# A change to a kernel

A Trainium2 kernel in Tile. Each change is traced through the code before it is run; then its result is given, and at the end why.

## The inputs

From the reference program:

~~~python
D_MODEL = 2048
BATCH = 1
SEQ = 256
DEPTH = 1
EPS = 1e-6
HEAD_DIM = 128
GLA_HEADS = 4
GLA_DK = 64
GLA_DV = 128
GLA_GATE_RANK = 16
GLA_TAU = 16.0
GLA_CHUNK = 64
DIL_HEADS = 12
DIL_PATTERNS = ((128, 1), (512, 4), (2048, 16))
ROPE_THETA = 500000.0
ROPE_DIM = HEAD_DIM // 4
MASK_VALUE = -1e30
PEER_HEADS = 8
PEER_NKEYS = 128
PEER_NEXPERTS = PEER_NKEYS * PEER_NKEYS
PEER_QDIM = 256
PEER_TOPK = 16
PEER_TOKEN_BLOCK = 128
GLA_QK_W = GLA_HEADS * GLA_DK
GLA_V_W = GLA_HEADS * GLA_DV
DIL_W = DIL_HEADS * HEAD_DIM
MIX_W = GLA_V_W + DIL_W
IN_SPLITS = (GLA_QK_W, GLA_QK_W, GLA_V_W, GLA_GATE_RANK, GLA_GATE_RANK, GLA_V_W, DIL_W, DIL_W, DIL_W)
IN_W = sum(IN_SPLITS)
MEM_LEN = 256
MIX_W_2 = D_MODEL
LRU_W = MIX_W_2 // 4
LRU_BLOCKS = 4
LRU_CONV = 4
LRU_C = 8.0
ML_W = 3 * MIX_W_2 // 8
ML_HEADS = 4
ML_DH = ML_W // ML_HEADS
ML_QKV_BLOCK = 4
ML_CONV = 4
ML_CHUNK = 128
MO_W = MIX_W_2 - LRU_W - ML_W
MO_HEADS = 6
MO_DH = MO_W // MO_HEADS
MOBA_BLOCK = 256
XA_DH = 128
def setup_inputs(seed=0):
    out = dict(first_inputs(seed))
    for name, value in second_inputs(seed + 1).items():
        if name != "x":
            out[name + "_2"] = value
    return out
def setup_inputs(seed=0):
    import zlib
    import numpy as np
    out = dict(_drawn_inputs(seed))
    spreads = {}
    factors = {'gla_bias_f': 2.737,
     'gla_out_g': 3.418,
     'q_norm_g': 5.546,
     'k_norm_g': 5.154,
     'mix_norm_g_2': 2.759,
     'lru_conv_b_2': 2.798,
     'lru_ba_2': 23.104,
     'lru_bx_2': 8.0,
     'ml_conv_b_2': 5.744,
     'ml_bi_2': 64.0,
     'ml_norm_g_2': 8.0,
     'xa_norm_g_2': 8.0,
     'mem_norm_g_2': 8.0,
     'final_norm_g_2': 7.48}
    for name, (base, spread) in spreads.items():
        noise = np.random.default_rng([zlib.crc32(name.encode()), seed]).standard_normal(out[name].shape)
        drawn = base * np.exp(spread * noise) if base else spread * noise
        out[name] = jnp.asarray(drawn.astype(out[name].dtype))
    for name, factor in factors.items():
        out[name] = (out[name] * factor).astype(out[name].dtype)
    return out
~~~

## The kernel

This version passes the check below. Parts that the changes do not touch are left out, as marked.

~~~python
import math
from contextlib import ExitStack
import numpy as np
import concourse.bass as bass
import concourse.tile as tile
from concourse import mybir
F32 = mybir.dt.float32
F32R = mybir.dt.float32r
BF = mybir.dt.bfloat16
I32 = mybir.dt.int32
U32 = mybir.dt.uint32
AF = mybir.ActivationFunctionType
OP = mybir.AluOpType
AX = mybir.AxisListType.X
PSUM = bass.MemoryType.PSUM
DRAM = bass.MemoryType.DRAM
P = 128
T = 256
D = 2048
KT = 16
EPS = 1e-6
LN_EPS = 1e-5
BIG = 1e30
# ... lines 24 to 33 left out
def _tok(w, cols):
    out = []
    for c0, n in cols:
        k = w.shape[0] // P
        out.append(w[:, c0:c0 + n].reshape(k // 4, 4, P, n).transpose(0, 2, 1, 3).reshape(-1))
    return np.concatenate(out)
def _feat(w, cols):
    out = []
    for c0, n in cols:
        out.append(w[:, c0:c0 + n].reshape(2, 8, P, n).transpose(0, 2, 1, 3).reshape(-1))
    return np.concatenate(out)
def _col(v, n):
    return np.ascontiguousarray(v.reshape(n, P).T)
# ... lines 47 to 123 left out
def _slopes(n):
    def pow2(m):
        st = 2.0 ** (-8.0 / m)
        return [st ** (j + 1) for j in range(m)]
    if math.log2(n).is_integer():
        return pow2(n)
    c = 2 ** int(math.floor(math.log2(n)))
    return pow2(c) + pow2(2 * c)[0::2][:n - c]
class K:
    def __init__(self, nc, tc, A, out, dbg=None, upto=9):
        self.nc, self.tc, self.A, self.out, self.dbg = nc, tc, A, out, dbg or {}
        with ExitStack() as ctx:
            self.ctx = ctx
            e = ctx.enter_context
            self.cp = e(tc.tile_pool(name="cp", bufs=1))
            self.at = e(tc.tile_pool(name="at", bufs=2))
            self.wp = e(tc.tile_pool(name="wp", bufs=2))
            self.sm = e(tc.tile_pool(name="sm", bufs=4))
            self.pg = e(tc.tile_pool(name="pg", bufs=4, space=PSUM))
            self.pt = e(tc.tile_pool(name="pt", bufs=4, space=PSUM))
# ... lines 144 to 150 left out
    def pool(self, name, side=None):
        return self.tc.tile_pool(name=name, bufs=1, side=side, reuse_waits="tile")
    def nm(self, s):
        self.uid += 1
        return f"{s}_{self.uid}"
    def tile(self, pool, shape, tag, dt=F32, bufs=None):
        return pool.tile(shape, dt, tag=tag, name=self.nm(tag), bufs=bufs)
    def mm(self, out, l, r, start=True, stop=True, **kw):
        self.nc.tensor.matmul(out, l, r, start=start, stop=stop, **kw)
    def tr(self, out, in_):
        self.nc.tensor.transpose(out, in_, self.ident)
    def ps(self, shape):
        t = self.tile(self.pt, [P, 512], "t")
        n = int(np.prod(shape[1:]))
        v = t[:shape[0], :n]
        if len(shape) == 3:
            v = v.rearrange("p (a b) -> p a b", a=shape[1])
        elif len(shape) == 4:
            v = v.rearrange("p (a b c) -> p a b c", a=shape[1], b=shape[2])
        return v
    def dump(self, name, ap, dst=None):
        if name in self.dbg:
            self.nc.sync.dma_start(self.dbg[name] if dst is None else dst(self.dbg[name]), ap)
    def const(self, name, shape=None, bc=False):
        src = self.A[name]
        if bc:
            t = self.tile(self.cp, [P, src.shape[1]], name)
            self.nc.sync.dma_start(t, src.to_broadcast([P, src.shape[1]]))
        else:
            t = self.tile(self.cp, list(src.shape), name)
            self.nc.sync.dma_start(t, src)
        return t
    def setup(self):
        self.n1 = self.const("n1")
        self.ones = self.tile(self.cp, [P, P], "ones")
        self.nc.gpsimd.memset(self.ones, 1.0)
    def rsq(self, dst, ss, scale, eps):
        v = self.nc.vector
        n = ss.shape[-1]
        a = self.tile(self.sm, [P, 32], "rq_a")[:, :n]
        b = self.tile(self.sm, [P, 32], "rq_b")[:, :n]
        y = self.tile(self.sm, [P, 32], "rq_y")[:, :n]
        v.tensor_scalar(a, ss, scale, eps, op0=OP.mult, op1=OP.add)
        v.tensor_scalar(y.bitcast(I32), a.bitcast(I32), -0.5, 1597463007.0, op0=OP.mult, op1=OP.add)
        for it in range(3):
            v.tensor_tensor(out=b, in0=y, in1=y, op=OP.mult)
            v.scalar_tensor_tensor(b, b, -0.5, a, op0=OP.mult, op1=OP.mult)
            v.scalar_tensor_tensor(dst if it == 2 else y, b, 1.5, y, op0=OP.add, op1=OP.mult)
    def wload(self, src, parts=1):
        nc = self.nc
        n = src.shape[-1]
        raw = self.tile(self.wp, [P, D], "raw", bufs=3)[:, :n]
        hi = self.tile(self.wp, [P, D], "hi", F32R)[:, :n]
        lo = self.tile(self.wp, [P, D], "lo", F32R)[:, :n]
        m = n // parts
        for i in range(parts):
            s = slice(i * m, (i + 1) * m)
            self.dma = nc.sync.dma_start(raw[:, s], src[:, s]).ins
            nc.scalar.activation(hi[:, s], raw[:, s], AF.Copy)
            nc.vector.tensor_tensor(out=lo[:, s], in0=raw[:, s], in1=hi[:, s].bitcast(F32), op=OP.subtract)
        return hi, lo
    def split(self, hi, lo, src, scale=None):
        nc = self.nc
        if scale is None:
            nc.scalar.activation(hi, src, AF.Copy)
            nc.vector.tensor_tensor(out=lo, in0=src, in1=hi.bitcast(F32), op=OP.subtract)
        else:
            nc.scalar.activation(hi, src, AF.Copy, scale=scale)
            nc.vector.scalar_tensor_tensor(lo, src, scale, hi.bitcast(F32), op0=OP.mult, op1=OP.subtract)
    def act_t(self, n=KT):
        hi = self.tile(self.at, [P, KT, T], "ath", F32R)
        lo = self.tile(self.at, [P, KT, T], "atl", F32R)
        return hi, lo
    def gemm_tok(self, xT, w, off, n, kt, evac, pre=None, post=None, first=1):
        xh, xl = xT
        pp = [self.tile(self.pg, [P, 512], "g")[:, :n] for _ in range(2)]
        for g in range(kt // 4):
            if pre is not None:
                pre(g)
            src = w[off:off + P * 4 * n].rearrange("(p f) -> p f", p=P)
            off += P * 4 * n
            hi, lo = self.wload(src, first if g == 0 else 1)
            hi = hi.rearrange("p (k n) -> p k n", k=4)
            lo = lo.rearrange("p (k n) -> p k n", k=4)
            for k in range(4):
                kk = 4 * g + k
                for tb in range(2):
                    s = slice(tb * P, (tb + 1) * P)
                    self.mm(pp[tb], xh[:, kk, s], hi[:, k, :], start=kk == 0, stop=False)
                    self.mm(pp[tb], xh[:, kk, s], lo[:, k, :], start=False, stop=False)
                    self.mm(pp[tb], xl[:, kk, s], hi[:, k, :], start=False, stop=kk == kt - 1)
        if post is not None:
            post(kt // 4)
        for tb in range(2):
            evac(tb, pp[tb])
        return off
    def gemm_feat(self, xT, w, off, evac):
        xh, xl = xT
        pp = [self.tile(self.pg, [P, 512], "g")[:, :T] for _ in range(2)]
        for g in range(2):
            src = w[off:off + P * D].rearrange("(p f) -> p f", p=P)
            off += P * D
            hi, lo = self.wload(src)
            hi = hi.rearrange("p (k n) -> p k n", k=8)
            lo = lo.rearrange("p (k n) -> p k n", k=8)
            for k in range(8):
                kk = 8 * g + k
                for j in range(2):
                    s = slice(j * P, (j + 1) * P)
                    self.mm(pp[j], hi[:, k, s], xh[:, kk, :], start=kk == 0, stop=False)
                    self.mm(pp[j], hi[:, k, s], xl[:, kk, :], start=False, stop=False)
                    self.mm(pp[j], lo[:, k, s], xh[:, kk, :], start=False, stop=kk == 15)
        for j in range(2):
            evac(j, pp[j])
        return off
    def rstd_in(self, src, pool, tags):
        s4 = self.tile(self.sm, [P, 2, 4], "s4")
        for tb in range(2):
            for c in range(4):
                tag, bufs = tags[c % len(tags)]
                t = self.tile(pool, [P, 512], tag, bufs=bufs)
                self.nc.sync.dma_start(t, src[tb * P:(tb + 1) * P, c * 512:(c + 1) * 512])
                self.nc.scalar.activation(t, t, AF.Square, accum_out=s4[:, tb, c:c + 1])
        return self.rstd_of(s4)
    def input_t(self, src, gain, g, hi, lo, pool, tag, bufs):
        t = self.tile(pool, [P, 4 * T], tag, bufs=bufs)
        self.nc.sync.dma_start(t, src[g].rearrange("p k t -> p (k t)"))
        for k in range(4):
            kk = 4 * g + k
            self.split(hi[:, kk, :], lo[:, kk, :], t[:, k * T:(k + 1) * T], gain[:, kk:kk + 1])
        return t
    def rbc(self, b, r, scale=None, tag="rbc"):
        p = self.ps([P, T])
        for tb in range(2):
            d = self.tile(self.sm, [P, P], "rdiag", bufs=1)
            self.nc.vector.tensor_scalar(d, self.ident, r[:, tb:tb + 1], scale, op0=OP.mult,
                                         **({} if scale is None else {"op1": OP.mult}))
            self.mm(p[:, tb * P:(tb + 1) * P], self.ones, d)
        o = self.tile(b, [P, T], tag, bufs=1)
        self.nc.scalar.copy(o, p)
        return o
    def to_t(self, c, gain, hi, lo):
        for k in range(4 * c, 4 * c + 4, 2):
            p = self.ps([P, 2, T])
            for i in range(2):
                for tb in range(2):
                    self.tr(p[:, i, tb * P:(tb + 1) * P], self.xt[:, tb, (k + i) * P:(k + i + 1) * P])
            for i in range(2):
                self.split(hi[:, k + i, :], lo[:, k + i, :], p[:, i, :], gain[:, k + i:k + i + 1])
    def add_x(self, tb, c, p, s4):
        x = self.xt[:, tb, c * 512:(c + 1) * 512]
        self.nc.vector.tensor_tensor(out=x, in0=x, in1=p, op=OP.add)
        j = self.tile(self.sm, [P, 512], "sqj", bufs=2)
        self.nc.scalar.activation(j, x, AF.Square, accum_out=s4[:, tb, c:c + 1])
    def rstd_of(self, s4):
        ss = self.tile(self.sm, [P, 2], "ss")
        self.nc.vector.tensor_reduce(ss, s4, axis=AX, op=OP.add)
        r = self.tile(self.sm, [P, 2], "rstd")
        self.rsq(r, ss, 1.0 / D, EPS)
        return r
    def residual(self, w, xT, kt, gain=None, post=None):
        s4 = self.tile(self.sm, [P, 2, 4], "s4")
        nxt = self.act_t() if gain is not None else None
        off = 0
        for c in range(4):
            def evac(tb, p):
                self.add_x(tb, c, p, s4)
                if post is not None:
                    post(tb, c)
            off = self.gemm_tok(xT, w, off, 512, kt, evac)
            if gain is not None:
                self.to_t(c, gain, *nxt)
        return self.rstd_of(s4), nxt
    def block1(self):
        nc, A = self.nc, self.A
        v, sc, gp = nc.vector, nc.scalar, nc.gpsimd
        ctx = ExitStack()
        xT = self.act_t()
        mT = self.act_t()
        gpool = ExitStack()
        b = gpool.enter_context(self.pool("gla", "right"))
        b1 = ctx.enter_context(self.pool("dil"))
        def cst(n, b=b):
            t = self.tile(b, list(A[n].shape), n)
            nc.sync.dma_start(t, A[n])
            return t
        def bcs(n, b=b):
            t = self.tile(b, [P, A[n].shape[1]], n)
            nc.sync.dma_start(t, A[n].to_broadcast([P, A[n].shape[1]]))
            return t
        w1, off = A["w1"], 0
        gd = self.tile(b, [P, 2, 2, 17], "gd")
        gp.memset(gd, 1.0)
        gate = self.tile(b, [P, 2, 512], "gate")
        one = self.tile(b, [P, 1], "one")
# ... lines 346 to 349 left out
        def pre(g):
            t = self.input_t(A["xT"], self.n1, g, *xT, b, ("qk", "va", "zp", "zp")[g], (1, 1, 2, 2)[g])
            gp.tensor_tensor(out=t, in0=t, in1=t, op=OP.mult)
            box[g] = t
        def ev0(tb, p):
            r1 = box["r"]
            sc.activation(gd[:, tb, :, :16], p[:, :32].rearrange("p (a b) -> p a b", a=2), AF.Copy, scale=r1[:, tb:tb + 1])
            sc.activation(gate[:, tb, :240], p[:, 32:], AF.Silu, scale=r1[:, tb:tb + 1])
        def sums(g):
            for tb in range(2):
                for k in range(16):
                    self.mm(ssp[:, tb, :], box[k // 4][:, (k % 4) * T + tb * P:(k % 4) * T + tb * P + P], ones,
                            start=k == 0, stop=k == 15)
            ss = self.tile(self.sm, [P, 2], "ss")
            v.tensor_copy(ss, ssp[:, :, 0])
            r = self.tile(self.sm, [P, 2], "rstd")
            self.rsq(r, ss, 1.0 / D, EPS)
            box["r"] = r
        off = self.gemm_tok(xT, w1, off, 272, KT, ev0, pre, sums, 4)
        r1 = box["r"]
        def late():
            nonlocal n2, up, gg, tri, ind, gm, qkg, cos, sin, cnt, cb
            self.ident = self.const("c_ident")
            up = self.tile(b, [17, 2, 256], "up")
            nc.sync.dma_start(up, A["gla_up"])
            tri, ind, gm, gg = cst("c_tri"), cst("c_ind"), cst("c_gmask"), bcs("gla_g")
            qkg = bcs("qk_g", b1)
            cos, sin, cnt, cb = (cst(n, b1) for n in ("c_cos", "c_sin", "c_cnt", "c_cbias"))
            n2 = self.const("n2")
        n2 = up = gg = tri = ind = gm = qkg = cos = sin = cnt = cb = None
        def ev1(tb, p):
            sc.activation(gate[:, tb, 240:], p, AF.Silu, scale=r1[:, tb:tb + 1])
        def pre_late(g):
            if g == 2:
                with self.tc.issue_after(self.dma):
                    late()
        off = self.gemm_tok(xT, w1, off, 272, KT, ev1, pre_late)
# ... lines 387 to 391 left out
        for tb in range(2):
# ... lines 393 to 395 left out
            gT = self.tile(b, [17, 2, P], "gT", bufs=2)
# ... lines 397 to 400 left out
            t1 = self.tile(b, [P, 2, 256], "la1")
            la = self.tile(b, [P, 2, 256], "la", bufs=2)
# ... lines 403 to 408 left out
        dec = self.tile(b, [P, 2, 2, 2, 2], "dec")
        for tb in range(2):
# ... lines 411 to 418 left out
            eb, enb, ec = (self.tile(b, [P, 2, 256], n, bufs=2) for n in ("eb", "enb", "ec"))
# ... lines 420 to 424 left out
        qk = self.tile(b, [P, 2, 512], "qk")
        va = self.tile(b, [P, 2, 512], "va")
        off = self.gemm_tok(xT, w1, off, 512, KT, lambda tb, p: sc.activation(qk[:, tb, :], p, AF.Copy, scale=r1[:, tb:tb + 1]))
        off = self.gemm_tok(xT, w1, off, 512, KT, lambda tb, p: sc.activation(va[:, tb, :], p, AF.Copy, scale=r1[:, tb:tb + 1]))
        zp, kiT, SS, incs = [], [], [], {}
        gla = {}
        def gla_a():
            for tb in range(2):
# ... lines 433 to 443 left out
                z = self.tile(b, [P, 4, 256], "zp", bufs=2)
# ... lines 445 to 447 left out
                kt = self.tile(b, [P, 4, P], "kiT")
                v.tensor_copy(kt, pk)
                zr = z.rearrange("p a (c e) -> p a c e", c=4)
                S = [self.tile(b, [P, 4, P], n, bufs=2) for n in ("eb", "enb")]
# ... lines 452 to 463 left out
            for d in range(2):
                order = [0, 1, 2, 3] if d == 0 else [3, 2, 1, 0]
                prev = None
                for o, ch in enumerate(order[:3]):
# ... lines 468 to 472 left out
                    s_ = self.tile(b, [P, 2, P], f"st{d}{o}")
# ... lines 474 to 485 left out
        def gla_b():
            st = gla["st"]
            ss = self.tile(b, [P, 2, 4], "gss")
            ot = []
            for tb in range(2):
# ... lines 491 to 500 left out
                o = self.tile(b, [P, 4, P], "la", bufs=2)
                j = self.tile(self.sm, [P, 512], "sqj", bufs=2)
# ... lines 503 to 509 left out
            rs = self.tile(b, [P, 2, 4], "grs")
# ... lines 511 to 519 left out
        def normrope(q, which):
            j = self.tile(b1, [P, 2, 512], "qsq", bufs=1)
            sc.activation(j, q, AF.Square)
            ss = self.tile(b1, [P, 8], "dss", bufs=2)
            v.tensor_reduce(ss, j.rearrange("p t (h e) -> p (t h) e", h=4), axis=AX, op=OP.add)
            rs = self.tile(b1, [P, 8], "drs", bufs=2)
# ... lines 526 to 530 left out
            a = self.tile(b1, [P, 2, 4, 32], "ropa")
            bb = self.tile(b1, [P, 2, 4, 32], "ropb")
# ... lines 533 to 539 left out
        def attn(b, q, k):
            out = []
            for hp in range(2):
                qT = self.tile(b, [P, 2, T], "qT", bufs=2)
                kT = self.tile(b, [P, 2, T], "kT", bufs=2)
# ... lines 545 to 552 left out
                for i in range(2):
# ... lines 554 to 556 left out
                    s = self.tile(b, [P, 2, T], "as", bufs=2)
                    v.tensor_tensor(out=s, in0=p, in1=cb, op=OP.add)
                    ss.append(s)
                for s in ss:
                    m = self.tile(self.sm, [P, 2], "am")
# ... lines 562 to 565 left out
                for s in ss:
                    den = self.tile(self.sm, [P, 2], "aden")
# ... lines 568 to 573 left out
                for s in ss:
# ... lines 575 to 578 left out
                    pT = self.tile(b, [P, 2, T], "pT", bufs=5)
# ... lines 580 to 582 left out
        def attn_out(g, pT, vv):
            for h in range(4):
                po = self.ps([P, T])
                for jb in range(2):
                    self.mm(po, vv[:, jb, h * P:(h + 1) * P], pT[h][:, jb, :], start=jb == 0, stop=jb == 1)
                kt = 4 + 4 * g + h
                self.split(mT[0][:, kt, :], mT[1][:, kt, :], po)
        for g in range(3):
            bq = b1 if g != 1 else b2
            q, k = (self.tile(bq, [P, 2, 512], n) for n in ("dq", "dk"))
# ... lines 593 to 597 left out
            if g == 0:
# ... lines 599 to 601 left out
                self.xt = self.tile(self.xp, [P, 2, D], "xt")
# ... lines 603 to 607 left out
            vv = self.tile(b2, [P, 2, 512], "dv", bufs=2)
            off = self.gemm_tok(xT, w1, off, 512, KT, lambda tb, p: sc.activation(vv[:, tb, :], p, AF.Copy, scale=r1[:, tb:tb + 1]))
            attn_out(g, pT, vv)
        self.r2, self.nxt = self.residual(A["wo1"], mT, KT, n2)
# ... lines 612 to 614 left out
    def peer(self):
        nc, A = self.nc, self.A
        v, sc, gp = nc.vector, nc.scalar, nc.gpsimd
        nmem, nmix = self.const("nmem"), self.const("nm")
        iota = self.const("c_iota")
        r2, xT = self.r2, self.nxt
        dram = self.ctx.enter_context(self.tc.tile_pool(name="gd", bufs=1, space=DRAM))
        gdr = self.tile(dram, [16, P, P * 16], "gdr")
        self.mkv = self.tile(dram, [P, 8, T], "mkv")
        ap_ = ExitStack()
        pa = ap_.enter_context(self.pool("pa"))
        rb2 = self.rbc(pa, r2)
        E = []
        def eslot(n):
            m = n % 16 // 8
            if len(E) == m:
                t = self.tile(self.at, [P, KT, T], "atl") if m == 0 else self.tile(pa, [P, KT, T], "e1")
                E.append(t)
            n %= 8
            return E[m][:, 2 * n:2 * n + 2, :]
        def act2(n):
            p = self.tile(self.pg, [P, 512], "g").rearrange("p (i t) -> p i t", i=2)
            for i in range(2):
                hi, lo = self.wload(A["down"][2 * n + i].rearrange("p k e -> p (k e)"))
                for k in range(KT):
                    s = slice(k * P, (k + 1) * P)
                    self.mm(p[:, i, :], hi[:, s], xT[0][:, k, :], start=k == 0, stop=False)
                    self.mm(p[:, i, :], hi[:, s], xT[1][:, k, :], start=False, stop=False)
                    self.mm(p[:, i, :], lo[:, s], xT[0][:, k, :], start=False, stop=k == KT - 1)
            e = eslot(n)
            v.tensor_tensor(out=e, in0=p, in1=rb2[:, None, :].broadcast_to([P, 2, T]), op=OP.mult)
            sc.activation(e, e, AF.Gelu_apprx_tanh)
        def gate2(n, G):
            ip, m = n % 4, n % 8
            hi, lo = (t[:, 2 * m:2 * m + 2, :] for t in W)
            w = eslot(n)
            v.tensor_tensor(out=w.rearrange("p i (a t) -> p i a t", t=16), in0=w.rearrange("p i (a t) -> p i a t", t=16),
                            in1=G[:, :, 2 * ip:2 * ip + 2, :].rearrange("p a i t -> p i a t"), op=OP.mult)
            self.split(hi, lo, w)
        tk = ExitStack()
        b = tk.enter_context(self.pool("tk"))
        tv = self.tile(b, [P, 2, 8, 2, 16], "tv")
        ti = self.tile(b, [P, 2, 8, 2, 16], "ti", U32)
        bv = self.tile(b, [P, 2, 8, 16], "bv")
        bp = self.tile(b, [P, 2, 8, 16], "bp", U32)
        def top16(vals, idx, s, n):
            s2 = self.tile(b, [P, 256], "tks")[:, :n]
            v.max(vals[:, 0:8], s)
            v.max_index(idx[:, 0:8], vals[:, 0:8], s)
            v.match_replace(s2, vals[:, 0:8], s, -3e38)
            v.max(vals[:, 8:16], s2)
            v.max_index(idx[:, 8:16], vals[:, 8:16], s2)
        def memory():
            xm = self.tile(pa, [P, KT, T], "e1")
            for g in range(4):
                t = self.tile(self.wp, [P, D], "raw", bufs=3)[:, :4 * T]
                nc.sync.dma_start(t, A["memT"][g].rearrange("p k t -> p (k t)"))
                for k in range(4):
                    kk = 4 * g + k
                    sc.activation(xm[:, kk, :], t[:, k * T:(k + 1) * T], AF.Copy, scale=nmem[:, kk:kk + 1])
            rm = self.rstd_in(A["mem"], b, (("cand", 1), ("doh", 1)))
            rbm = self.rbc(b, rm, tag="rbm")
            def spill(i, n, p):
                t = self.tile(self.sm, [P, 512], "sqj", bufs=2)[:, :n * T]
                if n == 1:
                    v.tensor_tensor(out=t, in0=p, in1=rbm, op=OP.mult)
                else:
                    sc.activation(t, p, AF.Copy, scale=rm[:, i // 2 - 2:i // 2 - 1])
                nc.sync.dma_start(self.mkv[:, i:i + n, :].rearrange("p a t -> p (a t)"), t)
            off = 0
            def load(off):
                t = self.tile(self.wp, [P, D], "raw", bufs=3)
                nc.sync.dma_start(t, A["xkv"][off:off + P * D].rearrange("(p f) -> p f", p=P))
                return t
            for c in range(2):
                pp = [self.tile(self.pg, [P, 512], "g")[:, :T] for _ in range(2)]
                for g in range(2):
                    t = load(off).rearrange("p (k n) -> p k n", k=8)
                    off += P * D
                    for k in range(8):
                        kk = 8 * g + k
                        for j in range(2):
                            self.mm(pp[j], t[:, k, j * P:(j + 1) * P], xm[:, kk, :], start=kk == 0, stop=kk == 15)
                for j in range(2):
                    spill(2 * c + j, 1, pp[j])
                yield
            pp = [self.tile(self.pg, [P, 512], "g") for _ in range(2)]
            for g in range(4):
                t = load(off).rearrange("p (k n) -> p k n", k=4)
                off += P * D
                for k in range(4):
                    kk = 4 * g + k
                    for tb in range(2):
                        self.mm(pp[tb], xm[:, kk, tb * P:(tb + 1) * P], t[:, k, :], start=kk == 0, stop=kk == 15)
            for tb in range(2):
                spill(4 + 2 * tb, 2, pp[tb])
            yield
        off = na = 0
        memg = memory()
        for h in range(8):
            key = self.tile(b, [P, 256], "key", bufs=2)
            nc.sync.dma_start(key, A["keys"][:, h * 256:(h + 1) * 256])
            q = self.tile(b, [P, 2, T], "pq", bufs=2)
            off = self.gemm_feat(xT, A["wq"], off, lambda j, p: sc.copy(q[:, j, :], p))
# ... lines 719 to 722 left out
            s = self.tile(b, [P, 2, 2, P], "psc", bufs=2)
            for tb in range(2):
                sc.activation(s[:, tb], p[:, tb], AF.Copy, scale=r2[:, tb:tb + 1])
            for tb in range(2):
                for c in range(2):
                    top16(tv[:, tb, h, c, :], ti[:, tb, h, c, :], s[:, tb, c, :], P)
                cand = self.tile(b, [P, 16, 16], "cand")
# ... lines 730 to 737 left out
        gi = self.tile(b, [P, 3, 2, 8, 16], "gi")
        tib = self.tile(b, [P, 2, 8, 2, 16], "tib", BF)
        v.tensor_copy(tib, ti)
        pos = self.tile(b, [P, 2, 2, 8, 16], "psc", I32, bufs=2)
        posb = self.tile(b, [P, 2, 2, 8, 16], "posb", BF)
        iob = self.tile(b, [P, 16], "iob", BF)
# ... lines 744 to 751 left out
        den = self.tile(b, [P, 16], "gden")
# ... lines 753 to 755 left out
        for tb in range(2):
            for hq in range(2):
                hs = slice(4 * hq, 4 * hq + 4)
                for c in range(2):
                    oh = self.tile(b, [P, 4, 16, 16], "doh", BF)
# ... lines 761 to 770 left out
        kT = self.tile(pa, [P, 3, T], "kT")
# ... lines 772 to 777 left out
        G0 = self.tile(pa, [P, 16, 8, 16], "G")
        with self.pool("oh") as b:
            for tg in range(16):
                st = self.tile(b, [P, P, 16], "gst", bufs=2)
                for hb in range(2):
                    t0 = tg * 16 + hb * 8
                    o2 = self.tile(b, [P, 8, P], "oh2", bufs=2)
                    o1 = self.tile(b, [P, 8, P], "oh1", bufs=2)
# ... lines 786 to 794 left out
                    for q4 in range(2):
# ... lines 796 to 798 left out
                        c0 = hb * 8 + q4 * 4
                        sc.copy(st[:, :, c0:c0 + 4].rearrange("p a t -> p t a"), p)
                gp.tensor_copy(G0[:, tg], st[:, :8, :])
                nc.sync.dma_start(gdr[tg], st.rearrange("p a t -> p (a t)"))
# ... lines 803 to 805 left out
        x2s = self.tile(self.sm, [P, 2, 4], "s4")
        pw = ap_.enter_context(self.pool("pw"))
        W = (self.tile(self.at, [P, KT, T], "ath", F32R), self.tile(pw, [P, KT, T], "wl", F32R))
        def gates(g):
            G = G0 if g == 0 else self.tile(pa, [P, 16, 8, 16], "G")
            if g > 0:
                nc.sync.dma_start(G.rearrange("p g a t -> p g (a t)"), gdr[:, :, g * 128:(g + 1) * 128].rearrange("g p a -> p g a"))
            for ip in range(4):
                gate2(4 * g + ip, G)
        def ups(g):
            hi_, lo_ = (t[:, g % 2 * 8:g % 2 * 8 + 8, :] for t in W)
            for dc in range(4):
                pp = [self.tile(self.pg, [P, 512], "g") for _ in range(2)]
                for hf in range(2):
                    hi, lo = self.wload(A["up"][g, dc, hf].rearrange("p k n -> p (k n)"))
                    for i in range(4):
# ... lines 822 to 824 left out
                        for tb in range(2):
                            ts_ = slice(tb * P, (tb + 1) * P)
                            self.mm(pp[tb], hi_[:, w, ts_], hi[:, s], start=first, stop=False)
                            self.mm(pp[tb], hi_[:, w, ts_], lo[:, s], start=False, stop=False)
                            self.mm(pp[tb], lo_[:, w, ts_], hi[:, s], start=False, stop=last)
                for tb in range(2):
                    if g < 15:
                        x = self.xt[:, tb, dc * 512:(dc + 1) * 512]
                        v.tensor_tensor(out=x, in0=x, in1=pp[tb], op=OP.add)
                    else:
                        self.add_x(tb, dc, pp[tb], x2s)
                if g == 15:
                    self.to_t(dc, nmix, *self.nxt)
        for g in range(16):
# ... lines 839 to 842 left out
            if g == 15:
                self.nxt = self.act_t()
            ups(g)
        ap_.close()
# ... lines 847 to 849 left out
    def block2(self):
        nc, A = self.nc, self.A
        v, sc, gp = nc.vector, nc.scalar, nc.gpsimd
        def cst(n, b):
            t = self.tile(b, list(A[n].shape), n)
            sc.dma_start(t, A[n])
            return t
        def bcs(n, b):
            t = self.tile(b, [P, A[n].shape[1]], n)
            sc.dma_start(t, A[n].to_broadcast([P, A[n].shape[1]]))
            return t
        one = self.tile(self.cp, [P, 1], "one")
        gp.memset(one, 1.0)
        hT, r3 = self.nxt, self.r3
        rb = self.rbc(self.cp, r3)
        rbq = self.rbc(self.cp, r3, P ** -0.5, "rbq")
# ... lines 866 to 869 left out
        self.o2 = 0
        def feat(evac):
            self.o2 = self.gemm_feat(hT, w2, self.o2, evac)
        def tok(n, evac):
            self.o2 = self.gemm_tok(hT, w2, self.o2, n, KT, evac)
        def conv(dst, src, w, bias):
            v.tensor_scalar(dst, src[:, 3:3 + T], w[:, 3:4], bias, op0=OP.mult, op1=OP.add)
            for j in range(3):
                v.scalar_tensor_tensor(dst, src[:, j:j + T], w[:, j:j + 1], dst, op0=OP.mult, op1=OP.add)
        with self.pool("lru") as b:
            lcw, lvec, lw = cst("lcw", b), cst("lvec", b), cst("lw", b)
            sp = self.tile(b, [P, 2, 4], "sp")
            sq = self.tile(b, [P, 4], "sq")
# ... lines 883 to 886 left out
            v.tensor_scalar(sp[:, 0], lam, -1.0, 0.0, op0=OP.mult, op1=OP.max)
            v.tensor_tensor(out=sp[:, 0], in0=sp[:, 0], in1=sq, op=OP.add)
            v.tensor_scalar(sp[:, 1], sp[:, 0], -8.0, None, op0=OP.mult)
            v.tensor_scalar(sp[:, 0], sp[:, 0], 8.0, None, op0=OP.mult)
            lx = self.tile(b, [P, 4, T + 3], "lx")
            xc = self.tile(b, [P, 4, T], "xc")
            lz = self.tile(b, [P, 4, T], "lz")
            gp.memset(lx[:, :, 0:3], 0.0)
            for c in range(2):
                feat(lambda j, p: v.tensor_tensor(out=lx[:, 2 * c + j, 3:], in0=p, in1=rb, op=OP.mult))
            for c in range(2):
                feat(lambda j, p: v.tensor_tensor(out=lz[:, 2 * c + j, :], in0=p, in1=rb, op=OP.mult))
            sc.activation(lz, lz, AF.Silu)
            for j in range(4):
                conv(xc[:, j, :], lx[:, j, :], lcw[:, j, :], lvec[:, 0, j:j + 1])
            lr = self.tile(b, [P, 4, T], "lr")
            li = self.tile(b, [P, 4, T], "li")
            for j in range(4):
                p = self.ps([P, 2, T])
                for i, dst in enumerate((lr, li)):
                    self.mm(p[:, i, :], lw[:, i, j, :], xc[:, j, :])
                    sc.activation(dst[:, j, :], p[:, i, :], AF.Sigmoid, bias=lvec[:, 1 + i, j:j + 1])
            th = self.tile(b, [P, 4, T], "th")
# ... lines 910 to 927 left out
        qT = self.tile(b, [P, 6, T], "mqT")
        kT = self.tile(b, [P, 6, T], "mkT")
        vt = self.tile(b, [P, 2, 4, 193], "mv")
        c0 = self.tile(b, [P, 6, 193], "c0")
        zg = self.tile(b, [P, 2, 768], "zg")
        ifg = self.tile(b, [P, 2, 8], "ifg")
# ... lines 934 to 937 left out
        def blockdiag(i):
            t = self.tile(bl, [P, 6, 32, 4], "bdw", bufs=2)
            v.tensor_tensor(out=t, in0=mw[:, i, :, None, :].broadcast_to([P, 6, 32, 4]),
                            in1=bd.rearrange("p (g o) -> p g o", o=4)[:, None].broadcast_to([P, 6, 32, 4]), op=OP.mult)
            return t.rearrange("p j g o -> p j (g o)")
        uc = self.tile(bl, [P, 6, T], "uc")
        with self.pool("ml2") as bu:
            u = self.tile(bu, [P, 6, T + 3], "u")
            gp.memset(u[:, :, 0:3], 0.0)
            for c in range(3):
                feat(lambda j, p: v.tensor_tensor(out=u[:, 2 * c + j, 3:], in0=p, in1=rb, op=OP.mult))
# ... lines 949 to 961 left out
        wk, wq = blockdiag(1), blockdiag(0)
# ... lines 963 to 968 left out
        def evb(tb, p):
            sc.activation(zg[:, tb, 388:], p[:, :380], AF.Silu, scale=r3s(tb))
            v.scalar_tensor_tensor(ifg[:, tb, :], p[:, 380:], r3s(tb), mb, op0=OP.mult, op1=OP.add)
        tok(388, evb)
        lf = self.tile(b, [P, 2, 4], "lf")
        t8 = self.tile(b, [P, 2, 4], "t8")
        fg = ifg[:, :, 4:8]
        sc.activation(t8, fg, AF.Abs)
        sc.activation(t8, t8, AF.Exp, scale=-1.0)
        sc.activation(t8, t8, AF.Ln, bias=one)
# ... lines 979 to 981 left out
        mx = self.tile(b, [P, 2, 8], "mx")
        rr = self.tile(b, [P, 2, 4], "rr")
# ... lines 984 to 986 left out
        for ch in range(2):
            dg = self.tile(b, [P, 4, P], "dg", bufs=2)
# ... lines 989 to 995 left out
        mp = self.tile(b, [P, 8], "mp")
        mpv = self.tile(b, [P, 4], "mpv")
        v.tensor_scalar(mx[:, 0, 0:4], mx[:, 0, 0:4], 0.0, None, op0=OP.max)
        pp = self.ps([P, 8])
# ... lines 1000 to 1003 left out
        nm4 = self.tile(b, [P, 2, 4], "nm4")
        v.tensor_scalar(nm4, mx[:, :, 0:4], -1.0, None, op0=OP.mult)
        em = self.tile(b, [P, 2, 4], "em")
        v.tensor_tensor(out=em, in0=mx[:, :, 0:4], in1=mx[:, :, 4:8], op=OP.add)
        sc.activation(em, em, AF.Exp, scale=-1.0)
        si = self.tile(b, [P, 2, 4], "si")
# ... lines 1010 to 1016 left out
        kw = self.tile(bl, [P, 4, 192], "kw")
# ... lines 1018 to 1043 left out
        hm = self.tile(b2, [P, 2, 4, 192], "hm")
# ... lines 1045 to 1047 left out
        mu = self.tile(b2, [P, 2, 4], "mu")
        va = self.tile(b2, [P, 8], "va")
        for ch in range(2):
            cs = slice(ch * P, (ch + 1) * P)
            S = es[ch]
# ... lines 1053 to 1062 left out
            ST = self.tile(b2, [P, 4, P], "ST")
            sc.copy(ST, pst)
            for hp in range(2):
# ... lines 1066 to 1069 left out
                nd = self.tile(b2, [P, 2, 193], "nd")
# ... lines 1071 to 1079 left out
                dn = self.tile(self.sm, [P, 2, 1], "mdn")
# ... lines 1081 to 1087 left out
        for tb in range(2):
# ... lines 1089 to 1091 left out
            j = self.tile(b2, [P, 4, 192], "hsq")
            sc.activation(j, hm[:, tb], AF.Square)
            v.tensor_reduce(va[:, 4 * tb:4 * tb + 4], j, axis=AX, op=OP.add)
        rs = self.tile(b2, [P, 8], "mrs")
# ... lines 1096 to 1112 left out
        mq = self.tile(b, [P, 6, T], "moq")
        mk = self.tile(b, [P, 6, T], "mok")
        for c in range(3):
            feat(lambda j, p: v.tensor_tensor(out=mq[:, 2 * c + j, :], in0=p, in1=rbq, op=OP.mult))
        for c in range(3):
            feat(lambda j, p: v.tensor_tensor(out=mk[:, 2 * c + j, :], in0=p, in1=rb, op=OP.mult))
        dist = cst("c_dist", b)
        mv = self.tile(b, [P, 2, 768], "mov")
        for c in range(2):
            tok(384, lambda tb, p: sc.activation(mv[:, tb, c * 384:(c + 1) * 384], p, AF.Copy, scale=r3s(tb)))
        oT = self.tile(b, [P, 6, T], "moT")
        sl = _slopes(6)
        rg = (slice(0, P), slice(P, 384))
        for hp in range(3):
            hs = (2 * hp, 2 * hp + 1)
            ss = []
            for h in hs:
# ... lines 1130 to 1132 left out
                s = self.tile(b, [P, 384], "mos", bufs=2)
# ... lines 1134 to 1136 left out
            for s in ss:
                m = self.tile(self.sm, [P, 2], "am")
                den = self.tile(self.sm, [P, 2], "aden")
# ... lines 1140 to 1150 left out
            for s in ss:
# ... lines 1152 to 1154 left out
                pT = self.tile(b, [P, 2, T], "mpT", bufs=2)
                gp.memset(pT[:, 1, :P], 0.0)
                sc.copy(pT[:, 0, :], pp[:, 0:2, :].rearrange("p a b -> p (a b)"))
                sc.copy(pT[:, 1, P:], pp[:, 2, :])
                pTs.append(pT)
            for h, pT in zip(hs, pTs):
                po = self.ps([P, T])
                for jb in range(2):
                    self.mm(po, mv[:, jb, h * P:(h + 1) * P], pT[:, jb, :], start=jb == 0, stop=jb == 1)
                sc.copy(oT[:, h, :], po)
        def gated(p, kt):
            t = self.tile(b, [P, T], "gt", bufs=2)
            v.tensor_tensor(out=t, in0=p, in1=rb, op=OP.mult)
            sc.activation(t, t, AF.Silu)
            v.tensor_tensor(out=t, in0=t, in1=oT[:, kt, :], op=OP.mult)
            self.split(yT[0][:, 10 + kt, :], yT[1][:, 10 + kt, :], t)
        for c in range(3):
            feat(lambda j, p: gated(p, 2 * c + j))
        ctx.close()
        r4, xT = self.residual(A["wo2"], yT, KT, nx)
        for tb in range(2):
            self.dump("x3", self.xt[:, tb, :], lambda a: a[tb * P:(tb + 1) * P])
        ctx = ExitStack()
        b = ctx.enter_context(self.pool("xa"))
        mk = self.tile(b, [P, 4, T], "mk")
        mv = self.tile(b, [P, 2, 512], "mv")
        sc.dma_start(mk, self.mkv[:, 0:4, :])
        sc.dma_start(mv.rearrange("p a n -> p (a n)"), self.mkv[:, 4:8, :].rearrange("p a t -> p (a t)"))
        fg_ = self.tile(b, [P, D], "fin_g")
        sc.dma_start(fg_, A["fin_g"].to_broadcast([P, D]))
        oT = self.act_t()
        rbq = self.rbc(b, r4, P ** -0.5, "rbq")
        q = self.tile(b, [P, 4, T], "xaq")
        off = 0
        for c in range(2):
            off = self.gemm_feat(xT, A["xq"], off, lambda j, p: v.tensor_tensor(out=q[:, 2 * c + j, :], in0=p, in1=rbq, op=OP.mult))
            hs = (2 * c, 2 * c + 1)
            pq = []
            for h in hs:
                p = self.ps([P, 2, T])
                for ib in range(2):
                    self.mm(p[:, ib, :], q[:, h, ib * P:(ib + 1) * P], mk[:, h, :])
                pq.append(p)
            ss, dens = [], []
            for p in pq:
                m = self.tile(self.sm, [P, 2], "am")
                den = self.tile(self.sm, [P, 2], "aden")
                v.tensor_reduce(m, p, axis=AX, op=OP.max)
                v.tensor_scalar(m, m, -1.0, None, op0=OP.mult)
                s = self.tile(b, [P, 2, T], "xas", bufs=2)
# ... lines 1205 to 1213 left out
            for s in ss:
# ... lines 1215 to 1218 left out
                pT = self.tile(b, [P, 2, T], "xpT", bufs=2)
# ... lines 1220 to 1226 left out
        fo = self.tile(b, [P, 2, D], "fo")
        def post(tb, c):
            s = slice(c * 512, (c + 1) * 512)
            v.tensor_tensor(out=fo[:, tb, s], in0=self.xt[:, tb, s], in1=fg_[:, s], op=OP.mult)
        r, _ = self.residual(A["xo"], oT, 4, post=post)
# ... lines 1232 to 1240 left out
def body(nc, tc, A, out, dbg=None, upto=9):
    K(nc, tc, A, out, dbg, upto)
def kernel(**inputs):
    import concourse.bacc as bacc
    from concourse.bass_utils import run_bass_kernel_spmd
    arrays = prep(inputs)
    nc = bacc.Bacc("TRN2", target_bir_lowering=False, num_devices=1)
    A = {n: nc.dram_tensor("in_" + n, a.shape, mybir.dt.from_np(a.dtype), kind="ExternalInput").ap()
         for n, a in arrays.items()}
    out = nc.dram_tensor("out", (T, D), F32, kind="ExternalOutput").ap()
    with tile.TileContext(nc, schedule_with_timeline_sim=True) as tc:
        body(nc, tc, A, out)
    r = run_bass_kernel_spmd(nc, [{"in_" + n: a for n, a in arrays.items()}], core_ids=[0])
    return np.asarray(r.results[0]["out"]).reshape(1, T, D)
~~~

## The check

Each version is built for the chip and then run in the instruction-level simulator with its race detector on. The run must end, and the outputs must be finite and agree with the reference within bounds. A version can fail by a data race, a semaphore race, a deadlock, NaN or inf, wrong values, a read of memory that it has not written, or a refusal by the build. The simulator fills memory that was never written with NaN and refuses most reads of bytes that still belong to an earlier tile. Tile gives a tile its slot at its first write; tiles of one tag take their slots in the order in which the code first writes them, while other ready work may be reordered; a deadlock over slots is found when the kernel is built. The race detector takes semaphore waits and drains, with what follows from them, as order. Queue order serves between TensorE's matmuls and transposes, except in the row-tile case below; on another engine it does not order a compute instruction's write after an earlier compute instruction's read, whatever the distance. It also counts as data races, when nothing orders them, two engines on one PSUM bank and 32-partition quadrant, reads included; two matmuls from different row tiles of one tiling mode into one bank and quadrant; and two Pool instructions in which different Q7 cores both read or both write the same 16 partitions, the cores being counted from each operand's start partition. A wait on an engine's compute instruction covers its earlier compute instructions. Most reads of SBUF or PSUM bytes last written under another tensor's name are refused, padding included.

## Change 1, to the kernel above

~~~diff
--- before.py
+++ after.py
@@ -217,12 +217,21 @@
         else:
             nc.scalar.activation(hi, src, AF.Copy, scale=scale)
             nc.vector.scalar_tensor_tensor(lo, src, scale, hi.bitcast(F32), op0=OP.mult, op1=OP.subtract)
-    def act_t(self, n=KT):
-        hi = self.tile(self.at, [P, KT, T], "ath", F32R)
-        lo = self.tile(self.at, [P, KT, T], "atl", F32R)
-        return hi, lo
+    def act_t(self):
+        t = self.tile(self.at, [P, KT, 2, T], "at", F32R)
+        return t[:, :, 0, :], t[:, :, 1, :], t
+    def mm3(self, p, hi, lo, xT, k):
+        if k == KT - 1:
+            self.mm(p[:, 1, :], lo, xT[0][:, k, :], start=False, stop=False)
+        self.mm(p, hi, xT[2][:, k], start=k == 0, stop=k == KT - 1)
+        if k < KT - 1:
+            self.mm(p[:, 1, :], lo, xT[0][:, k, :], start=False, stop=False)
+    def fold(self, dst, p, rb):
+        v = self.nc.vector
+        v.tensor_tensor(out=dst, in0=p[:, 0, :], in1=p[:, 1, :], op=OP.add)
+        v.tensor_tensor(out=dst, in0=dst, in1=rb, op=OP.mult)
     def gemm_tok(self, xT, w, off, n, kt, evac, pre=None, post=None, first=1):
-        xh, xl = xT
+        xh, xl, _ = xT
         pp = [self.tile(self.pg, [P, 512], "g")[:, :n] for _ in range(2)]
         for g in range(kt // 4):
             if pre is not None:
@@ -245,8 +254,7 @@
             evac(tb, pp[tb])
         return off
     def gemm_feat(self, xT, w, off, evac):
-        xh, xl = xT
-        pp = [self.tile(self.pg, [P, 512], "g")[:, :T] for _ in range(2)]
+        pp = [self.tile(self.pg, [P, 512], "g").rearrange("p (a t) -> p a t", a=2) for _ in range(2)]
         for g in range(2):
             src = w[off:off + P * D].rearrange("(p f) -> p f", p=P)
             off += P * D
@@ -257,9 +265,7 @@
                 kk = 8 * g + k
                 for j in range(2):
                     s = slice(j * P, (j + 1) * P)
-                    self.mm(pp[j], hi[:, k, s], xh[:, kk, :], start=kk == 0, stop=False)
-                    self.mm(pp[j], hi[:, k, s], xl[:, kk, :], start=False, stop=False)
-                    self.mm(pp[j], lo[:, k, s], xh[:, kk, :], start=False, stop=kk == 15)
+                    self.mm3(pp[j], hi[:, k, s], lo[:, k, s], xT, kk)
         for j in range(2):
             evac(j, pp[j])
         return off
@@ -319,7 +325,7 @@
                     post(tb, c)
             off = self.gemm_tok(xT, w, off, 512, kt, evac)
             if gain is not None:
-                self.to_t(c, gain, *nxt)
+                self.to_t(c, gain, *nxt[:2])
         return self.rstd_of(s4), nxt
     def block1(self):
         nc, A = self.nc, self.A
@@ -348,7 +354,7 @@
         ones = self.ones
         ssp = self.ps([P, 2, P])
         def pre(g):
-            t = self.input_t(A["xT"], self.n1, g, *xT, b, ("qk", "va", "zp", "zp")[g], (1, 1, 2, 2)[g])
+            t = self.input_t(A["xT"], self.n1, g, *xT[:2], b, ("qk", "va", "zp", "zp")[g], (1, 1, 2, 2)[g])
             gp.tensor_tensor(out=t, in0=t, in1=t, op=OP.mult)
             box[g] = t
         def ev0(tb, p):
@@ -624,25 +630,19 @@
         ap_ = ExitStack()
         pa = ap_.enter_context(self.pool("pa"))
         rb2 = self.rbc(pa, r2)
-        E = []
+        E = self.tile(self.at, [P, 32, T], "at")
         def eslot(n):
-            m = n % 16 // 8
-            if len(E) == m:
-                t = self.tile(self.at, [P, KT, T], "atl") if m == 0 else self.tile(pa, [P, KT, T], "e1")
-                E.append(t)
-            n %= 8
-            return E[m][:, 2 * n:2 * n + 2, :]
+            n %= 16
+            return E[:, 2 * n:2 * n + 2, :]
         def act2(n):
-            p = self.tile(self.pg, [P, 512], "g").rearrange("p (i t) -> p i t", i=2)
-            for i in range(2):
+            pp = [self.tile(self.pg, [P, 512], "g").rearrange("p (a t) -> p a t", a=2) for _ in range(2)]
+            e = eslot(n)
+            for i, p in enumerate(pp):
                 hi, lo = self.wload(A["down"][2 * n + i].rearrange("p k e -> p (k e)"))
                 for k in range(KT):
                     s = slice(k * P, (k + 1) * P)
-                    self.mm(p[:, i, :], hi[:, s], xT[0][:, k, :], start=k == 0, stop=False)
-                    self.mm(p[:, i, :], hi[:, s], xT[1][:, k, :], start=False, stop=False)
-                    self.mm(p[:, i, :], lo[:, s], xT[0][:, k, :], start=False, stop=k == KT - 1)
-            e = eslot(n)
-            v.tensor_tensor(out=e, in0=p, in1=rb2[:, None, :].broadcast_to([P, 2, T]), op=OP.mult)
+                    self.mm3(p, hi[:, s], lo[:, s], xT, k)
+                self.fold(e[:, i, :], p, rb2)
             sc.activation(e, e, AF.Gelu_apprx_tanh)
         def gate2(n, G):
             ip, m = n % 4, n % 8
@@ -665,7 +665,7 @@
             v.max(vals[:, 8:16], s2)
             v.max_index(idx[:, 8:16], vals[:, 8:16], s2)
         def memory():
-            xm = self.tile(pa, [P, KT, T], "e1")
+            xm = self.tile(pa, [P, KT, T], "xm")
             for g in range(4):
                 t = self.tile(self.wp, [P, D], "raw", bufs=3)[:, :4 * T]
                 nc.sync.dma_start(t, A["memT"][g].rearrange("p k t -> p (k t)"))
@@ -715,7 +715,7 @@
             key = self.tile(b, [P, 256], "key", bufs=2)
             nc.sync.dma_start(key, A["keys"][:, h * 256:(h + 1) * 256])
             q = self.tile(b, [P, 2, T], "pq", bufs=2)
-            off = self.gemm_feat(xT, A["wq"], off, lambda j, p: sc.copy(q[:, j, :], p))
+            off = self.gemm_feat(xT, A["wq"], off, lambda j, p: v.tensor_tensor(out=q[:, j, :], in0=p[:, 0, :], in1=p[:, 1, :], op=OP.add))
             p = self.ps([P, 2, 2, P])
             for tb in range(2):
                 for c in range(2):
@@ -805,7 +805,7 @@
                     na += 1
         x2s = self.tile(self.sm, [P, 2, 4], "s4")
         pw = ap_.enter_context(self.pool("pw"))
-        W = (self.tile(self.at, [P, KT, T], "ath", F32R), self.tile(pw, [P, KT, T], "wl", F32R))
+        W = (self.tile(pa, [P, KT, T], "xm", F32R), self.tile(pw, [P, KT, T], "wl", F32R))
         def gates(g):
             G = G0 if g == 0 else self.tile(pa, [P, 16, 8, 16], "G")
             if g > 0:
@@ -834,7 +834,7 @@
                     else:
                         self.add_x(tb, dc, pp[tb], x2s)
                 if g == 15:
-                    self.to_t(dc, nmix, *self.nxt)
+                    self.to_t(dc, nmix, *self.nxt[:2])
         for g in range(16):
             gates(g)
             while na < min(64, 4 * g + 20):
@@ -893,9 +893,9 @@
             lz = self.tile(b, [P, 4, T], "lz")
             gp.memset(lx[:, :, 0:3], 0.0)
             for c in range(2):
-                feat(lambda j, p: v.tensor_tensor(out=lx[:, 2 * c + j, 3:], in0=p, in1=rb, op=OP.mult))
+                feat(lambda j, p: self.fold(lx[:, 2 * c + j, 3:], p, rb))
             for c in range(2):
-                feat(lambda j, p: v.tensor_tensor(out=lz[:, 2 * c + j, :], in0=p, in1=rb, op=OP.mult))
+                feat(lambda j, p: self.fold(lz[:, 2 * c + j, :], p, rb))
             sc.activation(lz, lz, AF.Silu)
             for j in range(4):
                 conv(xc[:, j, :], lx[:, j, :], lcw[:, j, :], lvec[:, 0, j:j + 1])
@@ -945,7 +945,7 @@
             u = self.tile(bu, [P, 6, T + 3], "u")
             gp.memset(u[:, :, 0:3], 0.0)
             for c in range(3):
-                feat(lambda j, p: v.tensor_tensor(out=u[:, 2 * c + j, 3:], in0=p, in1=rb, op=OP.mult))
+                feat(lambda j, p: self.fold(u[:, 2 * c + j, 3:], p, rb))
             for j in range(6):
                 conv(uc[:, j, :], u[:, j, :], mcw[:, j, :], mcw[:, j, 4:5])
             sc.activation(uc, uc, AF.Silu)
@@ -1113,9 +1113,9 @@
         mq = self.tile(b, [P, 6, T], "moq")
         mk = self.tile(b, [P, 6, T], "mok")
         for c in range(3):
-            feat(lambda j, p: v.tensor_tensor(out=mq[:, 2 * c + j, :], in0=p, in1=rbq, op=OP.mult))
+            feat(lambda j, p: self.fold(mq[:, 2 * c + j, :], p, rbq))
         for c in range(3):
-            feat(lambda j, p: v.tensor_tensor(out=mk[:, 2 * c + j, :], in0=p, in1=rb, op=OP.mult))
+            feat(lambda j, p: self.fold(mk[:, 2 * c + j, :], p, rb))
         dist = cst("c_dist", b)
         mv = self.tile(b, [P, 2, 768], "mov")
         for c in range(2):
@@ -1164,7 +1164,7 @@
                 sc.copy(oT[:, h, :], po)
         def gated(p, kt):
             t = self.tile(b, [P, T], "gt", bufs=2)
-            v.tensor_tensor(out=t, in0=p, in1=rb, op=OP.mult)
+            self.fold(t, p, rb)
             sc.activation(t, t, AF.Silu)
             v.tensor_tensor(out=t, in0=t, in1=oT[:, kt, :], op=OP.mult)
             self.split(yT[0][:, 10 + kt, :], yT[1][:, 10 + kt, :], t)
@@ -1187,7 +1187,7 @@
         q = self.tile(b, [P, 4, T], "xaq")
         off = 0
         for c in range(2):
-            off = self.gemm_feat(xT, A["xq"], off, lambda j, p: v.tensor_tensor(out=q[:, 2 * c + j, :], in0=p, in1=rbq, op=OP.mult))
+            off = self.gemm_feat(xT, A["xq"], off, lambda j, p: self.fold(q[:, 2 * c + j, :], p, rbq))
             hs = (2 * c, 2 * c + 1)
             pq = []
             for h in hs:
~~~

### Trace

1. The diff, hunk by hunk.
   - `act_t` now makes one tile of tag "at", [P, 16, 2, 256] F32R, and returns two strided views and the whole tile. `mm3` and `fold` are new. `gemm_tok` unpacks three.
   - `gemm_feat` accumulates in pg tiles viewed [P, 2, 256], through `mm3`.
   - `residual` and `pre` pass the first two members only.
   - `E` becomes one "at" tile [P, 32, T]. `act2` takes two "g" tiles and folds each.
   - `xm` and `W[0]` share the pa tag "xm"; "e1", "ath" and "atl" go.
   - The `wq` evacuation becomes a VectorE add of `p[:, 0, :]` and `p[:, 1, :]`.
   - `to_t(dc, nmix, ...)` takes two members.
   - The evacuations for lx, lz, u, mq, mk, gated and xaq become `fold`.

2. Space. One "at" tile is 16 × 2 × 256 × 4 = 32768 bytes per partition, and two slots are 65536. Before, "ath" and "atl" each held two slots of 16384, also 65536. `E` at 32 × 256 × 4 = 32768 fits the same slot. In pa, one 16384-byte slot changes its tag from "e1" to "xm". The sum is unchanged, so space closes.

3. Does the slot rotation of "at" stall? The printed first writes are xT (slot 0), mT (slot 1), nxt from residual (slot 0 after xT's last read), and E (slot 1 after mT's last read in the wo1 gemm). `self.nxt = self.act_t()` at g = 15 needs slot 0, which is held by PEER's xT. The reader is `act2`, with `while na < min(64, 4 * g + 20)`: at g = 0 the limit is 20, at g = 5 it is 40, at g = 11 it is 64. All 64 calls are therefore written by g = 11, and slot 0 can be released before `to_t` in `ups(15)`. E's last reads are in `gates(15)`, before `ups(15)`. The next user of slot 1 comes in block2. No wait closes on itself.

4. Does E lose a chunk before use? `n %= 16` gives columns 2n to 2n+1 of 32. Call n = 0 uses 0:2, n = 8 uses 16:18, n = 15 uses 30:32, and n = 16 returns to 0:2. At g = 0 the limit of 20 allows act2(16..19) after gates(0) has read n = 0..3. At g = 5, calls through 39 reuse chunks last read by gates(5), n = 20..23. The index matches the old two-part form. Each chunk is written by `fold` before Gelu and `gate2` read it.

5. Does W[0] collide with `xm`? They are separate tiles of tag "xm", so W[0]'s first write in `gate2(0)` waits for the release of memory's xm. Memory's matmuls are written before `gate2(0)`, although the lines that advance `memg` are left out. W[0] is no longer in at, and its chunks are indexed `2 * m:2 * m + 2` with m = n % 8, as before. Each of its chunks is written by `split` in `gates` before `ups` reads it.

6. Is the accumulation in `mm3` sound? p is one bank: 2 × 256 × 4 = 2048 bytes.
   - k = 0: `start=True` with hi and `xT[2][:, 0]`, N = 512, clears the bits and writes both halves. lo @ xh then adds into half 1, whose bits are set.
   - k = 7: the full matmul adds, then lo adds.
   - k = 15: lo adds to half 1 first, then the full matmul with `stop=True` ends the group over the whole bank.

   The Trainium skill's PSUM page says that a matmul without `first_mm` adds where the bit is set, so half 0 is hi·xh and half 1 is hi·xl + lo·xh. N = 512 is the permitted moving maximum and one bank. All operands start at partition 0, so no row tiles arise. This closes.

7. Are the bytes of `xT[2][:, k]` written? `split` writes `hi[:, kk, :]` and `lo[:, kk, :]`, views of the same tile, for all kk. In `[:, k]` they lie as 512 adjacent elements, xh first and then xl. The name is one tile's, so the read is of written bytes.

8. Do the tuple arities agree? `gemm_tok` unpacks three, and mT, xT, yT and oT are indexed or come from `act_t`. `*nxt[:2]`, `*xT[:2]` and `*self.nxt[:2]` give hi and lo. yT's creation is in a left-out part; its printed uses index 0 and 1.

9. Do two "g" tiles per `act2` exhaust pg? bufs is 4, and each tile is freed by its `fold`. `ups` and `gemm_feat` also take two. Four suffice without a cycle.

10. Is the evacuation operand-legal? `v.tensor_tensor(out=dst, in0=p[:, 0, :], in1=p[:, 1, :], op=OP.add)` in `fold` has p from `self.pg`, a PSUM pool. Both tensor inputs are therefore in PSUM. The same holds for the `wq` lambda, `in0=p[:, 0, :], in1=p[:, 1, :]`. The old evacuation had one PSUM input and `rb` from SBUF. The Trainium skill's PSUM page allows a VectorE instruction at most one tensor input from PSUM; with two, the chip reads the second as zeros and reports no error. Its exceptions are pointer scalars and the two match-instruction pairs. `in1` is a [128, 256] tensor, so neither exception covers it.

11. What follows from step 10? If a builder check enforces the rule, the kernel is refused at the first such instruction, the `wq` evacuation at h = 0, or at `act2`'s `fold` if that is traced earlier. If it is not enforced, half 1 reads as zeros and every feature gemm keeps hi·xh only, dropping hi·xl + lo·xh. The PEER queries feed `top16`, where reduced precision can switch the chosen keys, and all later feature projections lose the correction too. The Trainium skill does not say whether the builder refuses it.

12. The remaining part of `fold`: `in0=dst, in1=rb` has both inputs in SBUF at partition 0, so there is no quadrant difference. It reads dst after the VectorE write, a dependency that Tile tracks. This closes.

13. Weighing. Slots, space, indices and accumulation hold. The fault is certain on every schedule: two PSUM tensor inputs to one VectorE instruction, in `fold` and in the `wq` evacuation. The rule is a static property of the operands, which a build can test before anything runs, so the leading forecast is a refusal by the build. Next come wrong values, from the second input read as zeros.

Verdict before the run: the build refuses it (chance of passing: 10 in 100).

### Result

The version was refused by the build.

~~~text
AssertionError: tensor_tensor: in0 and in1 cannot both be in PSUM; an instruction reads at most one non-scalar input from PSUM (copy one to SBUF first)
  line 148, in __init__: self.peer()
  line 718, in peer: off = self.gemm_feat(xT, A["wq"], off, lambda j, p: v.tensor_tensor(out=q[:, j, :], in0=p[:, 0, :], in1=p[:, 1, :], op=OP.add))
  line 270, in gemm_feat: evac(j, pp[j])
  line 718, in <lambda>: off = self.gemm_feat(xT, A["wq"], off, lambda j, p: v.tensor_tensor(out=q[:, j, :], in0=p[:, 0, :], in1=p[:, 1, :], op=OP.add))
~~~

## Trying a fix

Step 10 found it: the message names `in0` and `in1` of the `wq` lambda at line 718, reached through `evac(j, pp[j])` at line 270. `fold` has the same slip. One half must reach SBUF first; putting the copy in `fold` serves every evacuation, `wq` included.

~~~diff
--- before.py
+++ after.py
@@ -227,8 +227,10 @@
         if k < KT - 1:
             self.mm(p[:, 1, :], lo, xT[0][:, k, :], start=False, stop=False)
-    def fold(self, dst, p, rb):
+    def fold(self, dst, p, rb=None):
         v = self.nc.vector
-        v.tensor_tensor(out=dst, in0=p[:, 0, :], in1=p[:, 1, :], op=OP.add)
-        v.tensor_tensor(out=dst, in0=dst, in1=rb, op=OP.mult)
+        v.tensor_copy(dst, p[:, 1, :])
+        v.tensor_tensor(out=dst, in0=dst, in1=p[:, 0, :], op=OP.add)
+        if rb is not None:
+            v.tensor_tensor(out=dst, in0=dst, in1=rb, op=OP.mult)
     def gemm_tok(self, xT, w, off, n, kt, evac, pre=None, post=None, first=1):
         xh, xl, _ = xT
@@ -716,5 +718,5 @@
             nc.sync.dma_start(key, A["keys"][:, h * 256:(h + 1) * 256])
             q = self.tile(b, [P, 2, T], "pq", bufs=2)
-            off = self.gemm_feat(xT, A["wq"], off, lambda j, p: v.tensor_tensor(out=q[:, j, :], in0=p[:, 0, :], in1=p[:, 1, :], op=OP.add))
+            off = self.gemm_feat(xT, A["wq"], off, lambda j, p: self.fold(q[:, j, :], p))
             p = self.ps([P, 2, 2, P])
             for tb in range(2):
~~~

Each VectorE instruction in `fold` now has at most one PSUM input: the copy reads half 1, the add reads half 0 beside `dst` in SBUF. Every destination is fp32 SBUF, and Tile orders the in-place steps. No tile is added, so the space total stands. The remaining risk is a fault the refusal hid after line 718: a deadlock over the two "at" slots or the "xm" slot, or a left-out user of the old tuple. The printed order shows none. Chance of passing: 82 in 100.

The patched version passed the check.

The run confirms that the builder accepts the patched `fold` at all its uses and that the outputs agree; the patched version was not run on a chip. The patch cures the fault, and the 512-column matmuls of `mm3` stay. It adds one VectorE copy to each evacuation through `fold`. In the cause, "serves every evacuation" holds for those that add two halves; `gemm_tok` does not use `fold`. No further printed place needs mending.

## Why change 1 failed

The deciding rule is that a VectorE instruction may take at most one tensor input from PSUM, which the builder asserts and the Trainium skill's PSUM page states. Before the change, the three products of a feature gemm accumulated in one PSUM region, so its evacuation read a single PSUM tensor: `sc.copy` for `wq`, and elsewhere a `tensor_tensor` whose other input was an SBUF scale.

On a chip. The build refuses this version, so no program exists and nothing reaches a chip.

The trace in hindsight. The forecast was right, and step 10 decided it. Step 11 left open whether the builder enforces the rule and which place comes first; the message settles both: it refuses, at the `wq` lambda. Two details are false, though nothing rested on them. Step 8 says of `yT` that "its printed uses index 0 and 1", but `self.residual(A["wo2"], yT, KT, nx)` passes it whole to the three-way unpack in `gemm_tok`. Step 10 gives the old evacuation an `rb` input, which the old `wq` evacuation, `sc.copy(q[:, j, :], p)`, did not have. Steps 5 and 8 leaned on left-out lines, for the advance of `memg` and the creation of `yT`, and said so. The refused build did not test the slot, index and accumulation findings of steps 2 to 9; the patched version keeps those parts and passed the check.

To carry over. When a change splits an accumulation into two PSUM regions that are summed at evacuation, check that each VectorE instruction of the evacuation takes at most one tensor input from PSUM; pointer scalars do not count.
